# A change to a kernel

A Trainium2 kernel in Tile. Each change is traced through the code before it is run; then its result is given, and at the end why.

## The inputs

From the reference program:

~~~python
D_MODEL = 4096
BATCH = 1
SEQ = 256
DEPTH = 1
D_MIX = D_MODEL
HEAD_DIM = 128
W_A = 3 * D_MIX // 8
W_B = 5 * D_MIX // 16
W_C = D_MIX - W_A - W_B
H_A = W_A // HEAD_DIM
H_B = W_B // HEAD_DIM
CONV_WIDTH = 31
CHUNK = 128
POOL_WINDOWS = (2, 4, 8, 16)
N_POOL_GROUPS = len(POOL_WINDOWS)
C_GROUP = W_C // N_POOL_GROUPS
EPS = 1e-6
COL_WIDTHS = (W_A, W_A, W_A, W_B, W_B, W_B, W_C, W_C)
P_IN = 3 * W_A + 3 * W_B + 2 * W_C
SPLITS = (W_A, 2 * W_A, 3 * W_A, 3 * W_A + W_B, 3 * W_A + 2 * W_B, 3 * W_A + 3 * W_B, 3 * W_A + 3 * W_B + W_C)
kernel_name = "hybrid_conv_gmlp_pool_parallel_heads"
_first_inputs = setup_inputs
_narrow_inputs = setup_inputs
_drawn_inputs = setup_inputs
def setup_inputs(seed: int = 0) -> dict:
    key = jax.random.key(seed)
    ks = jax.random.split(key, 20)
    f32 = jnp.float32
    nrm = lambda k, shape, scale: jax.random.normal(k, shape, f32) * scale
    return {
        "x": nrm(ks[0], (BATCH, SEQ, D_MODEL), 1.0),
        "norm_g": 1.0 + nrm(ks[1], (DEPTH, D_MODEL), 0.02),
        "w_in": nrm(ks[2], (DEPTH, D_MODEL, P_IN), D_MODEL ** -0.5),
        "conv_w": nrm(ks[3], (DEPTH, CONV_WIDTH, W_A), CONV_WIDTH ** -0.5),
        "conv_b": nrm(ks[4], (DEPTH, W_A), 0.02),
        "a_ln_g": 1.0 + nrm(ks[5], (DEPTH, W_A), 0.02),
        "a_ln_b": nrm(ks[6], (DEPTH, W_A), 0.02),
        "a_pw": nrm(ks[7], (DEPTH, W_A, W_A), W_A ** -0.5),
        "b_ln_g": 1.0 + nrm(ks[8], (DEPTH, W_B), 0.02),
        "b_ln_b": nrm(ks[9], (DEPTH, W_B), 0.02),
        "b_ws": nrm(ks[10], (DEPTH, H_B, CHUNK, CHUNK), CHUNK ** -0.5),
        "b_bias": 1.0 + nrm(ks[11], (DEPTH, H_B, CHUNK), 0.02),
        "c_w": nrm(ks[12], (DEPTH, N_POOL_GROUPS, C_GROUP, C_GROUP), C_GROUP ** -0.5),
        "c_scale": 1.0 + nrm(ks[13], (DEPTH, W_C), 0.1),
        "w_out": nrm(ks[14], (DEPTH, D_MIX, D_MODEL), D_MIX ** -0.5),
        "final_g": 1.0 + nrm(ks[15], (D_MODEL,), 0.02),
    }
def setup_inputs(seed=0):
    import zlib
    import numpy as np
    out = dict(_first_inputs(seed))
    spreads = {}
    factors = {'norm_g': 4.441,
     'conv_b': 33.108,
     'a_ln_g': 64.0,
     'a_ln_b': 64.0,
     'b_ln_g': 44.379,
     'b_ln_b': 40.729,
     'b_bias': 31.315,
     'final_g': 7.997,
     'c_scale': 4.339}
    for name, (base, spread) in spreads.items():
        noise = np.random.default_rng([zlib.crc32(name.encode()), seed]).standard_normal(out[name].shape)
        drawn = base * np.exp(spread * noise) if base else spread * noise
        out[name] = __import__('jax').numpy.asarray(drawn.astype(out[name].dtype))
    for name, factor in factors.items():
        out[name] = (out[name] * factor).astype(out[name].dtype)
    return out
def setup_inputs(seed=0):
    out = dict(_narrow_inputs(seed))
    wider = {'a_ln_g': 8.74,
     'a_ln_b': 9.02,
     'b_ln_g': 5.36,
     'b_ln_b': 5.35,
     'b_bias': 5.15,
     'c_scale': 5.21,
     'final_g': 3.18}
    for name, times in wider.items():
        mean = out[name].mean()
        out[name] = (mean + times * (out[name] - mean)).astype(out[name].dtype)
    return out
def setup_inputs(seed=0):
    import zlib
    import numpy as np
    out = dict(_drawn_inputs(seed))
    spreads = {}
    factors = {}
    for name, (base, spread) in spreads.items():
        noise = np.random.default_rng([zlib.crc32(name.encode()), seed]).standard_normal(out[name].shape)
        drawn = base * np.exp(spread * noise) if base else spread * noise
        out[name] = __import__('jax').numpy.asarray(drawn.astype(out[name].dtype))
    for name, factor in factors.items():
        out[name] = (out[name] * factor).astype(out[name].dtype)
    return out
~~~

## The kernel

This version passes the check below. Parts that the changes do not touch are left out, as marked.

~~~python
from collections import deque
from contextlib import ExitStack
import numpy as np
import concourse.bass as bass
import concourse.tile as tile
from concourse import mybir
from concourse._compat import with_exitstack
F32 = mybir.dt.float32
F32R = mybir.dt.float32r
AF = mybir.ActivationFunctionType
ALU = mybir.AluOpType
PSUM = bass.MemoryType.PSUM
P = 128
D = 4096
S = 256
W_A, W_B, W_C = 1536, 1280, 1280
TA, TB, TC = W_A // P, W_B // P, W_C // P
KT = D // P
TAPS = 31
PAD = TAPS - 1
CPAD = 16
POOL_WINDOWS = (2, 4, 8, 16)
EPS = 1e-6
GELU_C = 0.044715
# ... lines 25 to 42 stand in the diff
C_BLOCKS = {0: [0, 1, 2], 1: [0, 1, 2], 2: [0, 1, 2, 3, 4], 3: [2, 3, 4], 4: [2, 3, 4]}
C_PIECES = [[0, 1], [2], [3, 4]]
PN = 0
PCW = PN + KT
PCB = PCW + TA * TAPS
PLG = PCB + TA
PLB = PLG + TA
PCS = PLB + TA
NPAR = PCS + TC
@with_exitstack
def trunk(ctx: ExitStack, tc: tile.TileContext, x, xt, params, w1, wv, w2, w_pw, w_c, w_o, wst, bbias, blg, blb, fg, out):
    nc = tc.nc
    const = ctx.enter_context(tc.tile_pool(name="const", bufs=1))
    acts = ctx.enter_context(tc.tile_pool(name="acts", bufs=1))
    wpool = ctx.enter_context(tc.tile_pool(name="wpool", bufs=1))
    tmp = ctx.enter_context(tc.tile_pool(name="tmp", bufs=1))
    ps_acc = ctx.enter_context(tc.tile_pool(name="ps_acc", bufs=6, space=PSUM))
# ... lines 60 to 74 stand in the diff
        hi, lo, use = pending.popleft()
        use(hi, lo)
    def feed(hi, lo, use):
        pending.append((hi, lo, use))
        if len(pending) > AHEAD:
            use_next()
    def drain():
        while pending:
            use_next()
    class Source:
        def __init__(self, ap):
            self.ap, self.at = ap, 0
        def load(self, n):
            t = wpool.tile([P, 2048], F32, tag="raw", name="w_raw", bufs=4)
            src = self.ap[self.at : self.at + P * n].rearrange("(p n) -> p n", p=P)
            nc.sync.dma_start(out=t[:, :n], in_=src)
            self.at += P * n
            return t
    def split(raw):
        n = raw.shape[-1]
        hi = wpool.tile([P, SUB], F32R, tag="hi", name="w_hi", bufs=3)
        lo = wpool.tile([P, SUB], F32R, tag="lo", name="w_lo", bufs=3)
# ... lines 97 to 103 stand in the diff
            raw = source.load(per * width)
            for j in range(0, per, nk):
                hi, lo = split(raw[:, j * width : (j + nk) * width])
                feed(
                    hi.rearrange("p (k w) -> p k w", k=nk),
# ... lines 109 to 126 stand in the diff
    r_tok = const.tile([P, 2], F32, name="r_tok")
    r_bc = const.tile([P, S], F32, name="r_bc")
    def small(name, shape, bufs=2):
        return tmp.tile(shape, F32, tag=name, name=name, bufs=bufs)
    def rsqrt(out_ap, a, n, tag):
        s = small(f"{tag}_s", [P, n], 1)
        nc.scalar.activation(out=s, in_=a, func=AF.Sqrt)
        y = small(f"{tag}_y", [P, n], 1)
        nc.vector.reciprocal(out=y, in_=s)
        nc.vector.tensor_tensor(out=s, in0=y, in1=y, op=ALU.mult)
        nc.vector.tensor_tensor(out=s, in0=s, in1=a, op=ALU.mult)
        nc.vector.tensor_scalar(out=s, in0=s, scalar1=-0.5, scalar2=1.5, op0=ALU.mult, op1=ALU.add)
        nc.vector.tensor_tensor(out=out_ap, in0=y, in1=s, op=ALU.mult)
# ... lines 140 to 145 stand in the diff
        nc.sync.dma_start(out=raw[:, : n * S], in_=src)
        for j in range(n):
            k = k0 + j
            t = act_tile()
            g = par[:, PN + k : PN + k + 1]
            piece = raw[:, j * S : (j + 1) * S]
            nc.scalar.activation(out=t[:, :S], in_=piece, func=AF.Copy, scale=g)
            nc.vector.scalar_tensor_tensor(
# ... lines 154 to 185 stand in the diff
            f, l = first and i == 0, last and i == len(rhs) - 1
            if not f:
                nc.tensor.matmul(ps[:, S:], lhsT=lo[:, i, w], rhs=a[:, :S], start=False, stop=False)
            nc.tensor.matmul(ps, lhsT=hi[:, i, w], rhs=a, start=f, stop=l and not f)
            if f:
                nc.tensor.matmul(ps[:, S:], lhsT=lo[:, i, w], rhs=a[:, :S], start=False, stop=l)
    def sum_halves(ps):
# ... lines 193 to 198 stand in the diff
        acc = {}
        def use(k0, nk, hi, lo):
            for i, item in enumerate(group):
                if k0 == 0:
                    acc[i] = ps_acc.tile([P, 512], F32, name="ps_acc")
                stationary_tile(acc[i], i, range(k0, k0 + nk), hi, lo, rhs[k0 : k0 + nk], k0 == 0, k0 + nk == n_k)
                if k0 + nk == n_k:
                    evacuate(item, acc.pop(i))
            if done:
                done(k0 + nk)
        stream(source, n_k, P * len(group), use)
    mid_ctx = ExitStack()
    mid = mid_ctx.enter_context(tc.tile_pool(name="mid", bufs=1))
    h_a = mid.tile([P, TA, PAD + S], F32, tag="m1", name="h_a")
    c_a = mid.tile([P, TA, S], F32, name="c_a")
# ... lines 214 to 220 stand in the diff
    def sigmoid_of(z, **kw):
        s = small("s", [P, S], 3)
        nc.scalar.activation(out=s, in_=z, func=AF.Sigmoid, **kw)
# ... lines 224 to 269 stand in the diff
        "a_glu": post_glu,
        "b_u": post_u,
        "b_gate": post_b_gate,
        "c_in": post_c_in,
        "c_gate": post_c_gate,
        "a_gate": post_a_gate,
# ... lines 276 to 284 stand in the diff
                    src = h_a[:, m, j : j + S]
                    if j == 0:
                        nc.vector.tensor_scalar(
                            out=c_a[:, m], in0=src, scalar1=w, scalar2=par[:, PCB + m : PCB + m + 1], op0=ALU.mult, op1=ALU.add
                        )
                    else:
# ... lines 291 to 297 stand in the diff
        return ps[:, :S]
# ... lines 299 to 376 stand in the diff
            for c in range(2):
                nc.tensor.matmul(
                    ps[:, c * P : (c + 1) * P],
                    lhsT=v[:, c, h * P : (h + 1) * P],
                    rhs=ws_sb[:, 0, h * P : (h + 1) * P],
# ... lines 382 to 396 stand in the diff
            halves = [(0, P, (m * P) // 320)]
            if (m * P) // 320 != (m * P + P - 1) // 320:
                halves = [(0, 64, (m * P) // 320), (64, P, (m * P + 64) // 320)]
            src = c[:, m]
            sums = [src]
            for lvl in range(max(g for _, _, g in halves) + 1):
                step = 1 << lvl
# ... lines 404 to 410 stand in the diff
                        w = POOL_WINDOWS[g]
                        fix = small("fix", [P, CPAD], 2)
                        nc.vector.tensor_tensor(
                            out=fix[p0:p1, : w - 1], in0=s[p0:p1, CPAD : CPAD + w - 1], in1=recip[p0:p1, : w - 1], op=ALU.mult
                        )
                        nc.vector.tensor_tensor(
                            out=c[p0:p1, m, CPAD : CPAD + w - 1],
                            in0=fix[p0:p1, : w - 1],
                            in1=c[p0:p1, m, CPAD : CPAD + w - 1],
                            op=ALU.subtract,
                        )
                        nc.vector.scalar_tensor_tensor(
                            out=c[p0:p1, m, CPAD + w - 1 :],
                            in0=s[p0:p1, CPAD + w - 1 :],
                            scalar=1.0 / w,
                            in1=c[p0:p1, m, CPAD + w - 1 :],
# ... lines 427 to 433 stand in the diff
    def first_group():
        group = first[0]
        acc = [ps_acc.tile([P, 512], F32, name="ps_acc") for _ in group]
        def use(k0, nk, hi, lo):
            for i, item in enumerate(group):
                stationary_tile(acc[i], i, None, hi, lo, xhl[k0 : k0 + nk], k0 == 0, k0 + nk == KT)
                if k0 + nk == KT:
                    evacuate_in(item, acc[i])
        at = 2
        for k0 in range(0, KT, 4):
            raw = src_w1.load(2048)
            if at < KT:
                n = min(4 if at < 8 else 8, KT - at)
                load_xt(at, n)
                at += n
            for j in (0, 2):
                hi, lo = split(raw[:, j * 512 : (j + 2) * 512])
                feed(
                    hi.rearrange("p (k w) -> p k w", k=2),
# ... lines 453 to 462 stand in the diff
    nc.sync.dma_start(out=ws_sb[:, 0], in_=wst)
    nc.sync.dma_start(out=ws_sb[:, 1], in_=bbias.partition_broadcast(P))
    ws3 = ws_sb[:, 0].rearrange("q (h p) -> q h p", p=P)
    nc.gpsimd.affine_select(
        out=ws3, in_=ws3, compare_op=ALU.is_ge, fill=0.0, base=0, pattern=[[0, TB], [1, P]], channel_multiplier=-1
    )
    def rows_product(ps, c, hi, lo, act, i, w0, w, f, l):
        th, tl = slice(c * P, (c + 1) * P), slice(S + c * P, S + (c + 1) * P)
        ws = slice(w0, w0 + w)
# ... lines 472 to 478 stand in the diff
            for c in range(2):
                if k0 == 0:
                    acc.append(ps_acc.tile([P, 512], F32, name="ps_acc"))
                for i in range(nk):
                    k = k0 + i
# ... lines 484 to 524 stand in the diff
        for piece in C_PIECES:
            blocks = [(k, m) for m in piece for k in C_BLOCKS[m]]
            raw = src_c.load(len(blocks) * P)
            hi, lo = split(raw[:, : len(blocks) * P])
            def use(hi, lo, piece=piece, half=half):
                at = 0
                for m in piece:
                    ks = C_BLOCKS[m]
                    ps = ps_acc.tile([P, 512], F32, name="ps_acc")
                    hb = hi[:, at * P : (at + len(ks)) * P].rearrange("p (k w) -> p k w", w=P)
                    lb = lo[:, at * P : (at + len(ks)) * P].rearrange("p (k w) -> p k w", w=P)
                    stationary_tile(ps, 0, None, hb, lb, [d_hl[5 * half + k] for k in ks], True, True)
# ... lines 537 to 542 stand in the diff
                        scalar=par[:, PCS + mm : PCS + mm + 1],
                        in1=late["c_gate"][:, mm],
                        op0=ALU.mult,
# ... lines 546 to 560 stand in the diff
    xn = outp.tile([P, 2, D], F32, name="xn")
    fg_bc = outp.tile([P, D], F32, name="fg_bc")
    ssq = outp.tile([P, 2, 8], F32, name="ssq")
    nc.sync.dma_start(out=fg_bc, in_=fg.partition_broadcast(P))
    y_hl = yb + yc + ya
    src_o = Source(w_o)
    def evacuate_out(c, ps, c0, w):
        z = xn[:, c, c0 : c0 + w]
        nc.vector.tensor_tensor(out=z, in0=ps[:, :w], in1=z, op=ALU.add)
        nc.scalar.activation(out=ps[:, :w], in_=z, func=AF.Square, accum_out=ssq[:, c, c0 // 512 : c0 // 512 + 1])
        nc.vector.tensor_tensor(out=z, in0=z, in1=fg_bc[:, c0 : c0 + w], op=ALU.mult)
    for c0 in range(0, D, 512):
        nc.sync.dma_start(out=xn[:, :, c0 : c0 + 512], in_=x[:, c0 : c0 + 512].rearrange("(c p) d -> p c d", p=P))
        project_rows(src_o, y_hl, c0, 512, evacuate_out)
    drain()
    for c in range(2):
        a = small("fin_a", [P, 1], 2)
        nc.vector.tensor_reduce(out=a, in_=ssq[:, c], axis=mybir.AxisListType.X, op=ALU.add)
        nc.vector.tensor_scalar(out=a, in0=a, scalar1=1.0 / D, scalar2=EPS, op0=ALU.mult, op1=ALU.add)
        r = small("fin_r", [P, 1], 2)
        rsqrt(r, a, 1, f"rf{c}")
        for q in range(4):
            z = xn[:, c, q * 1024 : (q + 1) * 1024]
            if q % 2:
                nc.scalar.activation(out=z, in_=z, func=AF.Copy, scale=r)
            else:
                nc.vector.tensor_scalar(out=z, in0=z, scalar1=r, scalar2=None, op0=ALU.mult)
            nc.sync.dma_start(out=out[c * P : (c + 1) * P, q * 1024 : (q + 1) * 1024], in_=z)
def _blocks(w, width, per):
    k = w.shape[0] // P
    return w.reshape(k // per, per, P, width).transpose(0, 2, 1, 3).reshape(-1)
def _stationary(w, groups):
    return [_blocks(np.concatenate([w[:, c : c + P] for _, _, c in g], axis=1), P * len(g), 2048 // (P * len(g))) for g in groups]
def _layout(inputs):
    a = {k: np.asarray(v) for k, v in inputs.items()}
    x = np.ascontiguousarray(a["x"][0])
    xt = x.T.reshape(KT, P, S)
    pieces, at = [], 0
    for n in [2, 4, 4] + [8] * 4:
        n = min(n, KT - at)
        if n > 0:
            pieces.append(xt[at : at + n].transpose(1, 0, 2).reshape(-1))
            at += n
    def cols(v):
        return v.reshape(-1, P).T
    params = np.concatenate(
        [
            cols(a["norm_g"][0]),
            a["conv_w"][0].reshape(TAPS, TA, P).transpose(2, 1, 0).reshape(P, TA * TAPS),
            cols(a["conv_b"][0]),
            cols(a["a_ln_g"][0]),
            cols(a["a_ln_b"][0]),
            cols(a["c_scale"][0]),
        ],
        axis=1,
    )
    w_in, w_out, pw, cw = a["w_in"][0], a["w_out"][0], a["a_pw"][0], a["c_w"][0]
    cblocks = []
    for half in range(2):
        full = np.zeros((640, 640), cw.dtype)
        for g in range(2):
            full[g * 320 : (g + 1) * 320, g * 320 : (g + 1) * 320] = cw[2 * half + g]
        for piece in C_PIECES:
            b = [full[k * P : (k + 1) * P, m * P : (m + 1) * P] for m in piece for k in C_BLOCKS[m]]
            cblocks.append(np.concatenate(b, axis=1).reshape(-1))
    order = np.concatenate([np.arange(W_A, D), np.arange(W_A)])
    w_o = w_out[order]
    return {
        "x": x,
        "xt": np.concatenate(pieces),
        "params": np.ascontiguousarray(params),
        "w1": np.concatenate(_stationary(w_in, groups_of(FIRST))),
        "wv": np.concatenate([_blocks(w_in[:, V_COL + c0 : V_COL + c0 + w], w, 2048 // w) for c0, w in V_CHUNKS]),
        "w2": np.concatenate(_stationary(w_in, groups_of(REST))),
        "w_pw": np.concatenate([_blocks(pw[:, g : g + 512], 512, 4) for g in range(0, W_A, 512)]),
        "w_c": np.concatenate(cblocks),
        "w_o": np.concatenate([_blocks(w_o[:, c : c + 512], 512, 4) for c in range(0, D, 512)]),
        "wst": np.ascontiguousarray(a["b_ws"][0].transpose(2, 0, 1).reshape(P, TB * P)),
        "bbias": np.ascontiguousarray(a["b_bias"][0].reshape(-1)),
        "blg": np.ascontiguousarray(a["b_ln_g"][0]),
# ... lines 641 to 643 left out
def kernel(**inputs):
    import concourse.bacc as _bacc
    from concourse.bass_utils import run_bass_kernel_spmd as _run
    nc = _bacc.Bacc("TRN2", target_bir_lowering=False, num_devices=1)
    arrays, args = {}, []
    for name, a in _layout(inputs).items():
        arrays[f"in_{name}_dram"] = a
        args.append(nc.dram_tensor(f"in_{name}_dram", a.shape, mybir.dt.from_np(a.dtype), kind="ExternalInput").ap())
    args.append(nc.dram_tensor("out_0_dram", (S, D), F32, kind="ExternalOutput").ap())
# ... lines 653 to 655 left out
    return r.results[0]["out_0_dram"].reshape(1, S, D)
~~~

## The check

Each version is built for the chip and then run in the instruction-level simulator with its race detector on. The run must end, and the outputs must be finite and agree with the reference within bounds. A version can fail by a data race, a semaphore race, a deadlock, NaN or inf, wrong values, a read of memory that it has not written, or a refusal by the build. The simulator fills memory that was never written with NaN and refuses most reads of bytes that still belong to an earlier tile. Tile gives a tile its slot at its first write; tiles of one tag take their slots in the order in which the code first writes them, while other ready work may be reordered; a deadlock over slots is found when the kernel is built.

## Change 1, to the kernel above

~~~diff
--- before.py
+++ after.py
@@ -25,18 +25,18 @@
 GELU_S = 1.5957691216057308
 SUB = 1024
 OFF = np.cumsum([0, W_A, W_A, W_A, W_B, W_B, W_B, W_C, W_C])
-FIRST = [("a_val", int(OFF[0]), TA), ("a_glu", int(OFF[1]), TA)]
+FIRST = [(n, int(OFF[i]) + m * P, 4, m) for m in range(0, TA, 4) for n, i in (("a_val", 0), ("a_glu", 1))]
 V_COL = int(OFF[4])
 V_CHUNKS = [(0, 512), (512, 512), (1024, 256)]
 REST = [
-    ("b_u", int(OFF[3]), TB),
-    ("b_gate", int(OFF[5]), TB),
-    ("c_in", int(OFF[6]), TC),
-    ("c_gate", int(OFF[7]), TC),
-    ("a_gate", int(OFF[2]), TA),
+    ("b_u", int(OFF[3]), TB, 0),
+    ("b_gate", int(OFF[5]), TB, 0),
+    ("c_in", int(OFF[6]), TC, 0),
+    ("c_gate", int(OFF[7]), TC, 0),
+    ("a_gate", int(OFF[2]), TA, 0),
 ]
 def tiles_of(sections):
-    return [(name, m, col + m * P) for name, col, n in sections for m in range(n)]
+    return [(name, first + i, col + i * P) for name, col, n, first in sections for i in range(n)]
 def groups_of(sections):
     t = tiles_of(sections)
     return [t[i : i + 4] for i in range(0, len(t), 4)]
@@ -60,15 +60,43 @@
     ps_aux = ctx.enter_context(tc.tile_pool(name="ps_aux", bufs=2, space=PSUM))
     def f32(ap):
         return ap.bitcast(F32)
-    beside = deque()
-    def run_beside(n):
-        while n > 0 and beside:
-            try:
-                n -= next(beside[0]) or 1
-            except StopIteration:
-                beside.popleft()
-    def finish_beside():
-        run_beside(1 << 30)
+    CREDIT = 1300
+    urgent, slow = deque(), deque()
+    credit, clock, asleep = [0], [0], {}
+    def step(q, task):
+        try:
+            n = next(task)
+            if n < 0:
+                asleep[task] = clock[0] - n
+            else:
+                credit[0] -= n
+        except StopIteration:
+            q.remove(task)
+    def run_one():
+        for q in (urgent, slow):
+            for task in q:
+                if asleep.get(task, 0) <= clock[0]:
+                    step(q, task)
+                    return True
+                if q is urgent:
+                    break
+        return False
+    def run_beside():
+        clock[0] += 1
+        credit[0] = min(credit[0] + CREDIT, 2 * CREDIT)
+        while credit[0] > 0 and run_one():
+            pass
+    def finish(task):
+        while task in slow:
+            step(slow, task)
+    def finish_all():
+        while urgent or slow:
+            clock[0] += 1
+            run_one()
+    def ew(n, mode=1):
+        return int(65 + n / 0.96 / mode)
+    E = ew(S)
+    WAIT = -3
     AHEAD = 2
     pending = deque()
     def use_next():
@@ -97,7 +125,7 @@
         nc.scalar.copy(out=hi[:, :n], in_=raw)
         nc.vector.tensor_tensor(out=lo[:, :n], in0=raw, in1=f32(hi[:, :n]), op=ALU.subtract)
         return hi, lo
-    def stream(source, n_k, width, use, beside_n=3):
+    def stream(source, n_k, width, use):
         nk = SUB // width
         per = 2 * nk
         for k0 in range(0, n_k, per):
@@ -109,18 +137,12 @@
                     lo.rearrange("p (k w) -> p k w", k=nk),
                     lambda h, l, k=k0 + j: use(k, nk, h, l),
                 )
-                run_beside(beside_n)
+                run_beside()
     par = const.tile([P, NPAR], F32, name="par")
     nc.sync.dma_start(out=par[:, :KT], in_=params[:, :KT])
-    xsrc = []
     src_w1 = Source(w1)
     ones = const.tile([P, P], F32, name="ones")
     nc.gpsimd.memset(ones, 1.0)
-    ident = const.tile([P, P], F32, name="ident")
-    nc.gpsimd.memset(ident, 0.0)
-    nc.gpsimd.affine_select(
-        out=ident, in_=ident, compare_op=ALU.not_equal, fill=1.0, base=0, pattern=[[-1, P]], channel_multiplier=1
-    )
     recip = const.tile([P, CPAD], F32, name="recip")
     for t in range(CPAD):
         nc.gpsimd.memset(recip[:, t : t + 1], 1.0 / (t + 1))
@@ -140,6 +162,15 @@
     def act_tile():
         return acts.tile([P, 2 * S], F32R, tag="act", name="act", bufs=KT)
     xhl = []
+    xsq = small("gb", [P, 2 * S], 2)
+    def add_squares(raw, n, start):
+        for j in range(0, n, 2):
+            piece = raw[:, j * S : (j + 2) * S]
+            if start and j == 0:
+                nc.vector.tensor_copy(out=xsq, in_=piece)
+            else:
+                nc.vector.tensor_tensor(out=xsq, in0=xsq, in1=piece, op=ALU.add)
+            yield ew(2 * S)
     def load_xt(k0, n):
         raw = wpool.tile([P, 2048], F32, tag="raw", name="x_raw", bufs=4)
         src = xt[k0 * P * S : (k0 + n) * P * S].rearrange("(p n) -> p n", p=P)
@@ -154,32 +185,29 @@
                 out=t[:, S:], in0=piece, scalar=g, in1=f32(t[:, :S]), op0=ALU.mult, op1=ALU.subtract
             )
             xhl.append(t)
+        nc.scalar.activation(out=raw[:, : n * S], in_=raw[:, : n * S], func=AF.Square)
+        urgent.append(add_squares(raw, n, k0 == 0))
     def to_act(src):
         t = act_tile()
         nc.scalar.copy(out=t[:, :S], in_=src)
         nc.vector.tensor_tensor(out=t[:, S:], in0=src, in1=f32(t[:, :S]), op=ALU.subtract)
         return t
     def token_factors():
-        ssq = small("ssq_x", [P, 2, 2], 1)
+        nc.vector.tensor_tensor(out=xsq[:, :S], in0=xsq[:, :S], in1=xsq[:, S:], op=ALU.add)
+        ps = ps_aux.tile([P, 512], F32, name="ps_aux")
+        nc.tensor.matmul(ps[:, :S], lhsT=ones, rhs=xsq[:, :S], start=True, stop=True)
+        pt = ps_aux.tile([P, 512], F32, name="ps_aux")
         for c in range(2):
-            for h in range(2):
-                raw = wpool.tile([P, 2048], F32, tag="raw", name="x_rows", bufs=4)
-                nc.sync.dma_start(out=raw, in_=x[c * P : (c + 1) * P, h * 2048 : (h + 1) * 2048])
-                nc.scalar.activation(out=raw, in_=raw, func=AF.Square, accum_out=ssq[:, c, h : h + 1])
-                yield
-        a = small("a_x", [P, 2], 1)
-        nc.vector.tensor_tensor(out=a, in0=ssq[:, :, 0], in1=ssq[:, :, 1], op=ALU.add)
-        nc.vector.tensor_scalar(out=a, in0=a, scalar1=1.0 / D, scalar2=EPS, op0=ALU.mult, op1=ALU.add)
-        rsqrt(r_tok, a, 2, "rx")
-        yield 3
-        diag = small("q", [P, 2, P], 2)
-        for c in range(2):
-            nc.vector.tensor_scalar(out=diag[:, c], in0=ident, scalar1=r_tok[:, c : c + 1], scalar2=None, op0=ALU.mult)
-        yield 9
-        ps = ps_aux.tile([P, 512], F32, name="ps_aux")
-        nc.tensor.matmul(ps[:, :S], lhsT=ones, rhs=diag.rearrange("p c t -> p (c t)"), start=True, stop=True)
-        yield 9
-        nc.scalar.copy(out=r_bc, in_=ps[:, :S])
+            nc.tensor.matmul(pt[:, c : c + 1], lhsT=xsq[:, c * P : (c + 1) * P], rhs=ones[:, :1], start=True, stop=True)
+        yield WAIT
+        a = small("ln_mu", [P, S], 1)
+        nc.scalar.activation(out=a, in_=ps[:, :S], func=AF.Copy, scale=1.0 / D, bias=EPS)
+        at = small("a_x", [P, 2], 1)
+        nc.scalar.activation(out=at, in_=pt[:, :2], func=AF.Copy, scale=1.0 / D, bias=EPS)
+        yield -1
+        rsqrt(r_bc, a, S, "ra")
+        rsqrt(r_tok, at, 2, "rv")
+        yield 6 * E
     def stationary_tile(ps, m, ks, hi, lo, rhs, first, last):
         for i, a in enumerate(rhs):
             w = slice(m * P, (m + 1) * P)
@@ -193,6 +221,7 @@
         t = small("t", [P, S], 4)
         nc.scalar.copy(out=t, in_=ps[:, S:])
         nc.vector.tensor_tensor(out=t, in0=ps[:, :S], in1=t, op=ALU.add)
+        credit[0] -= E
         return t
     def project(source, rhs, group, evacuate, done=None):
         n_k = len(rhs)
@@ -214,7 +243,7 @@
     u_b = mid.tile([P, TB, S], F32, name="u_b")
     v = mid.tile([P, 2, W_B], F32, tag="m2", name="v")
     ws_sb = mid.tile([P, 2, W_B], F32, tag="m3", name="ws_sb")
-    late = {}
+    late, tasks = {}, {}
     nc.gpsimd.memset(h_a[:, :, :PAD], 0.0)
     def times_r(t, o):
         nc.vector.tensor_tensor(out=o, in0=t, in1=r_bc, op=ALU.mult)
@@ -224,46 +253,55 @@
         return s
     def post_val(m, t):
         times_r(t, h_a[:, m, PAD:])
-        yield
+        yield E
     def post_glu(m, t):
         times_r(t, t)
         s = sigmoid_of(t)
-        yield
+        yield E
         nc.vector.tensor_tensor(out=h_a[:, m, PAD:], in0=h_a[:, m, PAD:], in1=s, op=ALU.mult)
-        yield
+        yield E
     def gelu_into(o, z, n):
         q = small("q", [P, n], 2)
         s = small("sg", [P, n], 2)
         nc.scalar.activation(out=q, in_=z, func=AF.Square)
-        yield
+        yield 0
         nc.vector.tensor_scalar(out=q, in0=q, scalar1=GELU_C, scalar2=1.0, op0=ALU.mult, op1=ALU.add)
         nc.vector.tensor_tensor(out=q, in0=q, in1=z, op=ALU.mult)
-        yield
+        yield ew(n, 2) + ew(n)
         nc.scalar.activation(out=s, in_=q, func=AF.Sigmoid, scale=GELU_S)
-        yield
+        yield 0
         nc.vector.tensor_tensor(out=o, in0=z, in1=s, op=ALU.mult)
-        yield
+        yield ew(n)
     def post_u(m, t):
         times_r(t, t)
-        yield
+        yield E
         yield from gelu_into(u_b[:, m], t, S)
     def silu_into(o, t):
         times_r(t, t)
-        yield
         s = sigmoid_of(t)
-        yield
+        yield E
         nc.vector.tensor_tensor(out=o, in0=t, in1=s, op=ALU.mult)
-        yield
+        yield E
     def post_b_gate(m, t):
         yield from silu_into(t, t)
         nc.vector.tensor_tensor(out=u_b[:, m], in0=u_b[:, m], in1=t, op=ALU.mult)
-        yield
+        yield E
     def post_c_in(m, t):
+        if "c" not in late:
+            finish(tasks["mix"])
+            late["c"] = mid.tile([P, TC, CPAD + S], F32, tag="m2", name="c_in")
+            late["c_gate"] = mid.tile([P, TC, S], F32, tag="m3", name="c_gate")
+            nc.gpsimd.memset(late["c"][:, :, :CPAD], 0.0)
         times_r(t, late["c"][:, m, CPAD:])
-        yield
+        yield E
+        if m == TC - 1:
+            tasks["pool"] = pool_c()
+            slow.append(tasks["pool"])
     def post_c_gate(m, t):
         yield from silu_into(late["c_gate"][:, m], t)
     def post_a_gate(m, t):
+        if "a_gate" not in late:
+            late["a_gate"] = mid.tile([P, TA, S], F32, tag="m1", name="a_gate")
         yield from silu_into(late["a_gate"][:, m], t)
     POST = {
         "a_val": post_val,
@@ -276,9 +314,11 @@
     }
     def evacuate_in(item, ps):
         name, m, _ = item
-        beside.append(POST[name](m, sum_halves(ps)))
-    def conv_a():
-        for m0 in range(0, TA, 2):
+        urgent.append(POST[name](m, sum_halves(ps)))
+        if name == "a_glu" and m % 4 == 3:
+            slow.append(conv_a(m - 3))
+    def conv_a(first):
+        for m0 in (first, first + 2):
             for j in range(TAPS):
                 for m in (m0, m0 + 1):
                     w = par[:, PCW + m * TAPS + j : PCW + m * TAPS + j + 1]
@@ -291,7 +331,10 @@
                         nc.vector.scalar_tensor_tensor(
                             out=c_a[:, m], in0=src, scalar=w, in1=c_a[:, m], op0=ALU.mult, op1=ALU.add
                         )
-                    yield
+                yield 2 * E
+        if first + 4 == TA:
+            tasks["norm_a"] = norm_a()
+            slow.append(tasks["norm_a"])
     def over_channels(acc):
         ps = ps_aux.tile([P, 512], F32, name="ps_aux")
         nc.tensor.matmul(ps[:, :S], lhsT=ones, rhs=acc, start=True, stop=True)
@@ -299,78 +342,79 @@
     def norm_a():
         acc = small("ln_acc", [P, S], 1)
         nc.vector.tensor_tensor(out=acc, in0=c_a[:, 0], in1=c_a[:, 1], op=ALU.add)
-        yield
+        yield E
         for m in range(2, TA):
             nc.vector.tensor_tensor(out=acc, in0=acc, in1=c_a[:, m], op=ALU.add)
-            yield
-        yield 9
+            yield E
+        yield WAIT
         ps = over_channels(acc)
-        yield 9
+        yield WAIT
         mu = small("ln_mu", [P, S], 1)
         nc.scalar.activation(out=mu, in_=ps, func=AF.Copy, scale=1.0 / W_A)
-        yield
+        yield E
         acc2 = small("ln_acc", [P, S], 1)
         for m in range(TA):
             nc.vector.tensor_tensor(out=c_a[:, m], in0=c_a[:, m], in1=mu, op=ALU.subtract)
-            yield
+            yield E
             s = acc2 if m == 0 else small("s", [P, S], 3)
             nc.scalar.activation(out=s, in_=c_a[:, m], func=AF.Square)
+            yield E
             if m:
-                yield
                 nc.vector.tensor_tensor(out=acc2, in0=acc2, in1=s, op=ALU.add)
-            yield
-        yield 9
+        yield WAIT
         ps = over_channels(acc2)
-        yield 9
+        yield WAIT
         a = small("ln_mu", [P, S], 1)
         nc.scalar.activation(out=a, in_=ps, func=AF.Copy, scale=1.0 / W_A, bias=EPS)
+        yield E
         rs = small("ln_rs", [P, S], 1)
         rsqrt(rs, a, S, "ra")
-        yield 4
+        yield 6 * E
         for m in range(TA):
             g, b = par[:, PLG + m : PLG + m + 1], par[:, PLB + m : PLB + m + 1]
             z = c_a[:, m]
             nc.vector.tensor_tensor(out=z, in0=z, in1=rs, op=ALU.mult)
-            yield
             nc.vector.tensor_scalar(out=z, in0=z, scalar1=g, scalar2=b, op0=ALU.mult, op1=ALU.add)
             s = sigmoid_of(z)
-            yield
+            yield E + ew(S, 2)
             nc.vector.tensor_tensor(out=z, in0=z, in1=s, op=ALU.mult)
-            yield
+            yield E
     def evacuate_v(c, ps, c0, w):
         z = v[:, c, c0 : c0 + w]
         nc.scalar.activation(out=z, in_=ps[:, :w], func=AF.Copy, scale=r_tok[:, c : c + 1])
-        beside.append(gelu_into(z, z, w))
+        urgent.append(gelu_into(z, z, w))
+        if c == 1 and c0 + w == W_B:
+            urgent.append(start_norm_v())
+    def start_norm_v():
+        yield 0
+        slow.appendleft(norm_v())
     def norm_v():
         stats = small("bn", [P, 2, len(V_CHUNKS), nc.vector.BN_STATS_DIM], 1)
         mv = small("bn_mv", [P, 2, 2], 1)
         for c in range(2):
             for i, (c0, w) in enumerate(V_CHUNKS):
                 nc.vector.bn_stats(out=stats[:, c, i], in_=v[:, c, c0 : c0 + w])
-                yield 2
+                yield ew(w)
             nc.vector.bn_aggr(out=mv[:, c], in_=stats[:, c])
-            yield
+            yield E // 4
         a = small("bn_a", [P, 2], 1)
         nc.vector.tensor_scalar(out=a, in0=mv[:, :, 1], scalar1=EPS, scalar2=None, op0=ALU.add)
         rs = small("bn_rs", [P, 2], 1)
         rsqrt(rs, a, 2, "rv")
-        yield 4
-        gb = {}
+        yield WAIT
         for c0, w in V_CHUNKS:
+            gb = {}
             for name, src in (("g", blg), ("b", blb)):
                 t = small("gb", [P, 512], 2)
                 nc.sync.dma_start(out=t[:, :w], in_=src[c0 : c0 + w].partition_broadcast(P))
                 gb[name] = t[:, :w]
+            yield 0
             for c in range(2):
                 z = v[:, c, c0 : c0 + w]
-                nc.vector.tensor_scalar(
-                    out=z, in0=z, scalar1=mv[:, c, 0:1], scalar2=rs[:, c : c + 1], op0=ALU.subtract, op1=ALU.mult
-                )
-                yield
-                nc.vector.tensor_tensor(out=z, in0=z, in1=gb["g"], op=ALU.mult)
-                yield 2
-                nc.vector.tensor_tensor(out=z, in0=z, in1=gb["b"], op=ALU.add)
-                yield 2
+                nc.vector.scalar_tensor_tensor(out=z, in0=z, scalar=mv[:, c, 0:1], in1=gb["g"], op0=ALU.subtract, op1=ALU.mult)
+                yield ew(w)
+                nc.vector.scalar_tensor_tensor(out=z, in0=z, scalar=rs[:, c : c + 1], in1=gb["b"], op0=ALU.mult, op1=ALU.add)
+                yield ew(w)
     def mix_b():
         for h in range(TB):
             ps = ps_aux.tile([P, 512], F32, name="ps_aux")
@@ -382,15 +426,14 @@
                     start=True,
                     stop=True,
                 )
-            t = small("t", [P, S], 4)
-            yield 3
+            t = small("m", [P, S], 1)
+            yield -2
             for c in range(2):
                 nc.vector.tensor_tensor(
                     out=t[:, c * P : (c + 1) * P], in0=ps[:, c * P : (c + 1) * P], in1=ws_sb[:, 1, h * P : (h + 1) * P], op=ALU.add
                 )
-            yield 2
             nc.vector.tensor_tensor(out=u_b[:, h], in0=u_b[:, h], in1=t, op=ALU.mult)
-            yield
+            yield 2 * E + 65
     def pool_c():
         c = late["c"]
         for m in range(TC):
@@ -404,7 +447,7 @@
                 s = small(f"win{lvl % 2}", [P, CPAD + S], 1)
                 nc.vector.tensor_tensor(out=s[:, step:], in0=sums[-1][:, step:], in1=sums[-1][:, : CPAD + S - step], op=ALU.add)
                 nc.gpsimd.memset(s[:, :step], 0.0)
-                yield
+                yield E
                 sums.append(s)
                 for p0, p1, g in halves:
                     if g == lvl:
@@ -427,7 +470,7 @@
                             op0=ALU.mult,
                             op1=ALU.subtract,
                         )
-                        yield 2
+                        yield E + 150
     src_wv, src_w2 = Source(wv), Source(w2)
     load_xt(0, 2)
     first = groups_of(FIRST)
@@ -453,10 +496,10 @@
                     lo.rearrange("p (k w) -> p k w", k=2),
                     lambda h, l, k=k0 + j: use(k, 2, h, l),
                 )
-                run_beside(3)
+                run_beside()
             if k0 == 16:
                 nc.sync.dma_start(out=par[:, KT:], in_=params[:, KT:])
-                beside.append(token_factors())
+        urgent.append(token_factors())
     first_group()
     for group in first[1:]:
         project(src_w1, xhl, group, evacuate_in)
@@ -472,7 +515,7 @@
         nc.tensor.matmul(ps[:, :w], lhsT=act[:, th], rhs=hi[:, i, ws], start=f, stop=False)
         nc.tensor.matmul(ps[:, :w], lhsT=act[:, th], rhs=lo[:, i, ws], start=False, stop=False)
         nc.tensor.matmul(ps[:, :w], lhsT=act[:, tl], rhs=hi[:, i, ws], start=False, stop=l)
-    def project_rows(source, rhs, c0, w, evacuate, beside_n=3):
+    def project_rows(source, rhs, c0, w, evacuate):
         acc = []
         n_k = len(rhs)
         def use(k0, nk, hi, lo):
@@ -484,41 +527,32 @@
                     rows_product(acc[c], c, hi, lo, rhs[k], i, 0, w, k == 0, k == n_k - 1)
                 if k0 + nk == n_k:
                     evacuate(c, acc[c], c0, w)
-        stream(source, n_k, w, use, beside_n)
+        stream(source, n_k, w, use)
     for c0, w in V_CHUNKS:
         project_rows(src_wv, xhl, c0, w, evacuate_v)
-    def later(*gens):
-        for g in gens:
-            yield from g()
+    hl = {}
+    def convert(k_done):
+        while len(hl) < k_done:
+            i = len(hl)
+            if i < TC:
+                if i == 0:
+                    finish(tasks["pool"])
+                hl[i] = to_act(late["c"][:, i, CPAD:])
+            elif i < TC + TA:
+                if i == TC:
+                    finish(tasks["norm_a"])
+                hl[i] = to_act(c_a[:, i - TC])
+            else:
+                hl[i] = to_act(u_b[:, i - TC - TA])
+            credit[0] -= E
     rest = groups_of(REST)
-    ready = {}
-    queue_b = deque()
     for gi, group in enumerate(rest):
-        names = {n for n, _, _ in group}
-        if gi == 1:
-            beside.append(later(norm_v, conv_a, norm_a))
-        if "c_in" in names and "c" not in late:
-            pass
-        ready[gi] = names
-        if gi == 5:
-            drain()
-            finish_beside()
-            beside.append(mix_b())
-            drain()
-            finish_beside()
-            late["c"] = mid.tile([P, TC, CPAD + S], F32, tag="m2", name="c_in")
-            late["c_gate"] = mid.tile([P, TC, S], F32, tag="m3", name="c_gate")
-            nc.gpsimd.memset(late["c"][:, :, :CPAD], 0.0)
-            late["a_gate"] = mid.tile([P, TA, S], F32, tag="m1", name="a_gate")
-        if gi == 9:
-            beside.append(pool_c())
-        last = gi == len(rest) - 1
-        project(src_w2, xhl, group, evacuate_in)
+        if gi == 3:
+            tasks["mix"] = mix_b()
+            slow.append(tasks["mix"])
+        project(src_w2, xhl, group, evacuate_in, convert if gi == len(rest) - 1 else None)
     drain()
-    finish_beside()
-    d_hl = [to_act(late["c"][:, m, CPAD:]) for m in range(TC)]
-    h_hl = [to_act(c_a[:, m]) for m in range(TA)]
-    yb = [to_act(u_b[:, m]) for m in range(TB)]
+    d_hl, h_hl, yb = [[hl[i] for i in r] for r in (range(TC), range(TC, TC + TA), range(TC + TA, KT))]
     yc, ya = [], []
     src_c = Source(w_c)
     for half in range(2):
@@ -537,6 +571,7 @@
                     at += len(ks)
                     mm = 5 * half + m
                     t = sum_halves(ps)
+                    credit[0] -= E
                     nc.vector.scalar_tensor_tensor(
                         out=late["c_gate"][:, mm],
                         in0=t,
@@ -546,15 +581,21 @@
                         op1=ALU.mult,
                     )
             feed(hi, lo, use)
+            run_beside()
     def evacuate_pw(m, ps):
         t = sum_halves(ps)
         nc.vector.tensor_tensor(out=late["a_gate"][:, m], in0=late["a_gate"][:, m], in1=t, op=ALU.mult)
+    def convert_c():
+        for m in range(TC):
+            yc.append(to_act(late["c_gate"][:, m]))
+            yield E
     src_pw = Source(w_pw)
     for g0 in range(0, TA, 4):
         project(src_pw, h_hl, list(range(g0, g0 + 4)), evacuate_pw)
         if g0 == 0:
-            yc += [to_act(late["c_gate"][:, m]) for m in range(TC)]
+            slow.append(convert_c())
     drain()
+    finish_all()
     ya += [to_act(late["a_gate"][:, m]) for m in range(TA)]
     mid_ctx.close()
     outp = ctx.enter_context(tc.tile_pool(name="outp", bufs=1))
~~~

### Trace

1. Hunks in order.
 - `FIRST`/`REST`/`tiles_of`: sections become four-tuples, and a_val and a_glu groups alternate.
 - Scheduler: `beside` becomes `urgent` and `slow` with credit, clock and sleep.
 - `stream`: loses `beside_n`. `ident` goes.
 - `load_xt`: squares `raw` in place. `xsq` is a new tile under tag gb.
 - `token_factors`: uses ones-matmuls into two ps_aux banks instead of re-reading x.
 - `post_*`: yields carry costs. The late tiles (tags m1, m2, m3) are created on demand.
 - `conv_a`: runs per four channels. `norm_a` and `pool_c` are queued as tasks.
 - `norm_v`: two fused operations per chunk.
 - `mix_b`: tag m replaces t.
 - REST loop: `convert` runs inside the last group.
 - C loop: gains `run_beside`. `convert_c` becomes a slow task, and `finish_all` comes before `ya`.

2. Layout. `FIRST` gives a_val 0-3, a_glu 0-3, a_val 4-7 and so on, with column `OFF[i]+m*P` and index `first + i`. The host packs `w1` through the same `groups_of(FIRST)`, so the two sides agree. Each item is still a triple, so `for _, _, c in g` works.

3. Scheduler mechanics. Can a deque change under iteration? `step(q, task)` is followed at once by `return True`, so the iterator is not used again. Every visible yield carries a number, so `n < 0` never meets None. Only the head of `urgent` runs (`if q is urgent: break`), hence urgent tasks are strictly FIFO.

4. Squares. `load_xt` makes its hi and lo parts from `piece` first, then squares `raw` in place, and Tile orders that write after the reads. Sizes are 2, 4, 4, 8, 8, 6, all even, so pairs of 512 columns fit. The first task copies into `xsq` (`start and j == 0`), so nothing unwritten is read. A step costs ew(512)=598. Tick 1 has 1300 credits and emits x0's copy and both x1 adds. An eight-block load needs 2392 against 2600 per `k0`, so the `raw` tiles (4 slots) get their last readers promptly. Their adds need no later raw tile.

5. Token factors. It is appended after the loop, behind all adds in FIFO. `ps` and `pt` fill the two ps_aux slots. Does the second `start=True` in `pt` spoil column 0? The Trainium skill's PSUM page says that flag clears bits over the bank, not data, and neither column accumulates, so column 0 survives. With `lhsT=xsq[:, c*P:...]`, `rhs=ones[:, :1]`, the output is [128,1] per token, as `r_tok` needs. `ones` as lhsT gives the sum on all rows, as `r_bc` needs. Operands are F32 in SBUF, and ScalarE reads PSUM. The scale 1/D plus EPS then rsqrt reproduces the old factor.

6. Who writes `r_bc` before `times_r`? Post tasks of group 0 are appended at the evacuation, which occurs after first_group returns, behind token_factors. While that sleeps, the head blocks them. `evacuate_v`, which reads `r_tok` outside the queue, comes five groups later.

7. conv_a. It is queued when glu m%4==3 is evacuated, while that tile's `post_glu` was just queued in `urgent`. Those tasks never yield negative, so slow work cannot overtake them. The convs do not sleep, so they run FIFO, and the last queues norm_a.

8. norm_v and mix. norm_v enters at the front of `slow` early in gi=0; about 9.3k of work at 1300 per tick ends within that group. (z-mean)*g then *rs+b equals the old three steps. The gb slots (2) are reused per chunk after the earlier reads, and `xsq` is long finished.

9. Does mix at h=8 read `u_b[:, 8]` before `post_u` writes it? Tiles u8 and u9 belong to gi=2, whose last use is popped by the second feed of gi=3, before tick 2. Each h does `yield -2`, so h=8 comes no sooner than about 16 ticks after the task begins in gi=3. The urgent posts are emitted long before, even if norm_a has finished. The gate and mix multiplications of `u_b` commute.

10. Late tiles. `post_c_in` calls `finish(tasks["mix"])` before `late["c"]` takes m2 (v) and `c_gate` takes m3 (ws_sb), so every reader precedes. `a_gate` takes m1 (h_a) at gi=11. The convs cost 3*62*662 = 123k, and 104 ticks before REST plus 176 through gi=10 supply over 300k, so the convs are emitted by then. c_gate posts follow c_in 0 in FIFO, so the key exists.

11. ps_aux: at most norm_a's bank and mix's bank are held together, two of two, and neither reader needs a third.

12. `convert`. With `done(k0+nk)` it runs after the matmuls of those k, so act slot i is freed by xhl[i] before hl[i] needs it. At i=0 the pool finishes, at i=10 norm_a does. Both keys exist: c_in 9 is evacuated at the start of gi=8. The ranges 10, 12, 10 fill 32.

13. After `drain()` four a_gate `t` tiles are held by unfinished posts; t has 4 slots. Does C's fifth `t` block? Credit has reached the cap 2600; the final uses charge 4E+4E = 2648, leaving -48. The first C tick gives 1252 and emits posts 8 and 9, the second emits 10 and 11. The third feed is the first to call `sum_halves`. Those posts need no later t in any case.

14. yc: `convert_c` starts after project g0=0, whose first feeds popped the last C uses, so the ten d_hl slots are free and `c_gate` is final. `finish_all` completes yc before `y_hl`. a_gate was already emitted before `evacuate_pw` multiplies it.

15. Space per partition, 32-byte padding. const 1824+32+1024+512+64 = 3456; acts 65536; wpool 57344; tmp large tags 27904 including m 1024; tmp small tags 608; mid 13728+12288+10240+10880+10240 = 57376. The sum is 212224 against about 212992 (224 less 16 KiB). It fits by a few hundred bytes. Tags ra and rv already had these shapes. After mid closes, outp needs 49216, less than mid did.

16. Weighing. No fault was found. The riskiest access is mix's read of `u_b[:, 8]` and `v` without an explicit finish; `yield -2` and the front placement in `slow.appendleft(norm_v())` close it. The space margin is the remaining doubt, since omitted lines could hold a tile. The forecast is a pass.

Verdict before the run: it passes the check (chance of passing: 86 in 100).

### Result

The version passed the check.

## Why change 1 passed

A near version read memory that it had not written, or went out of bounds:

~~~text
RuntimeError: Attempt to read data for sbuf tensor gb_96 (id: 11) accessed memory that's uninitialized
~~~

From that version to this one:

~~~diff
--- before.py
+++ after.py
@@ -164,8 +164,8 @@
     xhl = []
     xsq = small("gb", [P, 2 * S], 2)
-    def add_squares(raw, n):
+    def add_squares(raw, n, start):
         for j in range(0, n, 2):
             piece = raw[:, j * S : (j + 2) * S]
-            if len(xhl) == n and j == 0:
+            if start and j == 0:
                 nc.vector.tensor_copy(out=xsq, in_=piece)
             else:
@@ -187,5 +187,5 @@
             xhl.append(t)
         nc.scalar.activation(out=raw[:, : n * S], in_=raw[:, : n * S], func=AF.Square)
-        urgent.append(add_squares(raw, n))
+        urgent.append(add_squares(raw, n, k0 == 0))
     def to_act(src):
         t = act_tile()
~~~

The rule comes from the code: a generator body runs when it is stepped, not when it is created. `urgent.append(add_squares(raw, n, k0 == 0))` fixes `start` at the call, so only the task of `load_xt(0, 2)` carries true. `run_one` steps only the head of `urgent`, so that task comes first and `tensor_copy(out=xsq, in_=piece)` precedes every add into `xsq`.

The near version tested `len(xhl) == n` inside the body. `load_xt(0, 2)` leaves two entries, but no `run_beside()` comes before `load_xt(2, 4)` in the first trip, so `xhl` already holds 6 when the body first runs, and 6 is not 2. The later loads fail too. The two of 4 see 6 or more, and the two of 8 and the last of 6 see at least 18. The copy is never emitted, and the first instruction on `xsq` is the `tensor_tensor` whose `in0=xsq` was never written. The message names `gb_96`; tag `gb` serves `xsq` and the `norm_v` broadcasts, and the broadcasts are written by DMA first, so the tile is very likely `xsq`. Nothing on a chip was run.

The trace in hindsight. The forecast was right. Step 4 decides it with "The first task copies into `xsq`", resting on the FIFO order of step 3; it does not say that the flag is taken at the call while the body runs later, which is what the near version lost. Step 16 called the `u_b[:, 8]` and `v` reads the riskiest, not this one. The result settles the space doubt: the build accepted the allocation, which the printed lines put at 212224 bytes, a few hundred below the limit of about 208 KiB. Step 15 rested on left-out lines holding no further tile.

To carry over. When work moves into generators that are queued and stepped later, check each condition in the body for state that changes between the call and the first step, above all the one that selects the initialising write of an accumulator.
